# A change to a kernel

A Trainium2 kernel in raw Bass. Each change is traced through the code before it is run; then its result is given, and at the end why.

## The inputs

From the reference program:

~~~python
D_MODEL = 2048
BATCH = 1
SEQ = 256
DEPTH = 1
CHUNK = 64
HEAD_DIM = 64
A_Q_HEADS = D_MODEL // 2 // HEAD_DIM
A_KV_HEADS = A_Q_HEADS // 8
A_GROUP = A_Q_HEADS // A_KV_HEADS
A_WINDOW = 128
A_WINDOW_CHUNKS = A_WINDOW // CHUNK
B_HEADS = D_MODEL // 2 // HEAD_DIM
B_LEFT_CHUNKS = 8
B_REL_CLIP = 256
T5_BUCKETS = 32
T5_MAX_DIST = 128
D_FF = -(-8 * D_MODEL // (3 * 256)) * 256
A_QW = A_Q_HEADS * HEAD_DIM
A_KVW = A_KV_HEADS * HEAD_DIM
B_W = B_HEADS * HEAD_DIM
IN_COLS = A_QW + 2 * A_KVW + 3 * B_W + 2 * D_MODEL
EPS = 1e-6
NEG = -1e30
kernel_name = 'hybrid_swa_sink_chunk_relbias_block'
_drawn_inputs = setup_inputs
def setup_inputs(seed: int = 0) -> dict:
    key = jax.random.key(seed)
    ks = jax.random.split(key, 17)
    def nrm(k, shape, scale):
        return jax.random.normal(k, shape, jnp.float32) * scale
    return {
        'x': nrm(ks[0], (BATCH, SEQ, D_MODEL), 1.0),
        'norm_mix_g': 1.0 + nrm(ks[1], (DEPTH, D_MODEL), 0.02),
        'w_in': nrm(ks[2], (DEPTH, D_MODEL, IN_COLS), D_MODEL ** -0.5),
        'q_norm_a': 1.0 + nrm(ks[3], (DEPTH, HEAD_DIM), 0.02),
        'k_norm_a': 1.0 + nrm(ks[4], (DEPTH, HEAD_DIM), 0.02),
        'sink_a': nrm(ks[5], (DEPTH, A_Q_HEADS), 1.0),
        't5_bias': nrm(ks[6], (T5_BUCKETS, A_Q_HEADS), 0.3),
        'q_norm_b': 1.0 + nrm(ks[7], (DEPTH, HEAD_DIM), 0.02),
        'k_norm_b': 1.0 + nrm(ks[8], (DEPTH, HEAD_DIM), 0.02),
        'rel_bias_b': nrm(ks[9], (DEPTH, B_HEADS, 2 * B_REL_CLIP + 1), 0.3),
        'w_branch_a': nrm(ks[10], (DEPTH, A_QW, D_MODEL), A_QW ** -0.5),
        'w_branch_b': nrm(ks[11], (DEPTH, B_W, D_MODEL), B_W ** -0.5),
        'w_out': nrm(ks[12], (DEPTH, D_MODEL, D_MODEL), D_MODEL ** -0.5),
        'norm_ffn_g': 1.0 + nrm(ks[13], (DEPTH, D_MODEL), 0.02),
        'w_ffn_gate': nrm(ks[14], (DEPTH, D_MODEL, D_FF), D_MODEL ** -0.5),
        'w_ffn_up': nrm(ks[15], (DEPTH, D_MODEL, D_FF), D_MODEL ** -0.5),
        'w_ffn_down': nrm(ks[16], (DEPTH, D_FF, D_MODEL), D_FF ** -0.5),
    }
def setup_inputs(seed=0):
    import zlib
    import numpy as np
    out = dict(_drawn_inputs(seed))
    spreads = {}
    factors = {'norm_mix_g': 8.0,
     'q_norm_a': 8.0,
     'k_norm_a': 8.0,
     'sink_a': 8.0,
     'q_norm_b': 8.0,
     'k_norm_b': 8.0,
     'norm_ffn_g': 3.788}
    for name, (base, spread) in spreads.items():
        noise = np.random.default_rng([zlib.crc32(name.encode()), seed]).standard_normal(out[name].shape)
        drawn = base * np.exp(spread * noise) if base else spread * noise
        out[name] = __import__('jax').numpy.asarray(drawn.astype(out[name].dtype))
    for name, factor in factors.items():
        out[name] = (out[name] * factor).astype(out[name].dtype)
    return out
~~~

## The kernel

This version passes the check below. Parts that the changes do not touch are left out, as marked.

~~~python
from contextlib import ExitStack
import numpy as np
import concourse.bass as bass
from concourse import mybir
F32 = mybir.dt.float32
F32R = mybir.dt.float32r
ACT = mybir.ActivationFunctionType
ALU = mybir.AluOpType
AX = mybir.AxisListType
P = 128
COLS = 512
GROUP = COLS // P
HD = 64
PIECE_KT = 2
CHUNK_KT = 4
RAW_SLOTS = 4
SPLIT_SLOTS = 4
BIAS_SLOTS = 4
FF_BLOCKS = 4
EPS = 1e-6
NEG = -1e30
REL = 384
ORIGIN = 255
class Job:
    def __init__(self, kind, n, weight, row0, col0, cols, kts, lhs, kt0, pair):
        self.kind = kind
# ... lines 27 to 30 left out
        self.lhs, self.kt0 = lhs, kt0
# ... lines 32 to 34 left out
        self.set = None
        self.slot = 0
        self.done = 0
        self.prev = self.before = None
# ... lines 39 to 47 left out
        j.set = a.set + (b.set - a.set) * i
    if deep:
        j.prev = stepped(a.prev, b.prev, i, False)
        j.before = stepped(a.before, b.before, i, False)
    return j
def plan(d, qa, kva, qb, dff):
    kt = d // P
    kb = qa // P
    jobs, segments = [], []
    turn = [0]
    def job(kind, n, weight, row0, col0, cols, kts, lhs, kt0, pair=None):
        if pair is None:
            pair = turn[0]
            turn[0] ^= 1
        jobs.append(Job(kind, n, weight, row0, col0, cols, kts, lhs, kt0, pair))
        return jobs[-1]
    b0 = qa + 2 * kva
    ga0 = b0 + 3 * qb
    job("kv", 0, "w_in", 0, qa, 2 * kva, kt, "x", 0)
    for n in range(qa // COLS):
        job("qk", n, "w_in", 0, n * COLS, COLS, kt, "x", 0)
    for n in range(2 * qb // COLS):
        job("qk", n + qa // COLS, "w_in", 0, b0 + n * COLS, COLS, kt, "x", 0)
    for n in range(qb // COLS):
        job("v", n, "w_in", 0, b0 + 2 * qb + n * COLS, COLS, kt, "x", 0)
    for n in range(d // COLS):
        job("ga", n, "w_in", 0, ga0 + n * COLS, COLS, kt, "x", 0)
    loops = []
# ... lines 76 to 81 left out
    turn[0] = 0
# ... lines 83 to 96 left out
    last_of, piece, sets = {}, 0, 0
    for a, j in enumerate(jobs):
        j.piece0 = piece
        piece += j.pieces
        j.prev = jobs[a - 1] if a else None
        j.before = last_of.get(j.pair)
        last_of[j.pair] = j
        if j.kind in ("qk", "kv", "bb", "out", "up"):
            j.set = sets
            sets += 1
    at = 0
    for start, width, count in loops:
        segments.append(jobs[at:start])
        segments.append((jobs[start:start + width], jobs[start + width:start + 2 * width], count))
        at = start + width * count
    segments.append(jobs[at:])
    return jobs, segments
def build(nc, x, norm_mix_g, w_in, q_norm_a, k_norm_a, sink_a, t5_bias, q_norm_b, k_norm_b, rel_bias_b,
          w_branch_a, w_branch_b, w_out, norm_ffn_g, w_ffn_gate, w_ffn_up, w_ffn_down, onehot, out):
    _, S, D = x.shape
    T = S // P
    KT = D // P
    NB = D // COLS
    QA, QB = w_branch_a.shape[1], w_branch_b.shape[1]
    KVA = (w_in.shape[2] - QA - 3 * QB - 2 * D) // 2
    HA = QA // HD
    KVH = KVA // HD
    PAIRS = QA // P
    NATT = 2 * PAIRS
    NH = COLS // HD
    NG = 2 * KT + 4
    HP = P // 2
    assert T == 2 and KVA == P and QA == QB and HA == t5_bias.shape[1] and S == 4 * HD
    jobs, segments = plan(D, QA, KVA, QB, w_ffn_gate.shape[2])
# ... lines 131 to 133 left out
    LAST_DOWN = jobs[-1].done
    with ExitStack() as ctx:
        top = [nc.sbuf_base + (-nc.sbuf_base) % 64]
        def take(nbytes):
            offset = top[0]
            top[0] += nbytes + (-nbytes) % 32
            return offset
        def at(name, shape, dt, offset):
            return nc.alloc_sbuf_tensor_at(name, shape, dt, offset=offset)
        def sb(name, shape, dt=F32):
            return at(name, shape, dt, take(int(np.prod(shape[1:])) * 4))
        def sem(name):
            return ctx.enter_context(nc.semaphore(name))
# ... lines 147 to 149 left out
        xT_hi = sb("xT_hi", [P, KT, S], F32R)
        xT_lo = sb("xT_lo", [P, KT, S], F32R)
# ... lines 152 to 154 left out
        squares = at("squares", [P, T, D], F32, o_oT)
# ... lines 156 to 169 left out
        x_rows = at("x_rows", [P, T, D], F32, o_gate)
# ... lines 171 to 176 left out
        staged = at("staged", [P, T, COLS], F32, o_stage + 2 * T * COLS * 4)
        ident = sb("ident", [P, P])
        mix_rows = sb("mix_rows", [KT, P])
        g_col = sb("g_col", [P, NG])
# ... lines 181 to 184 left out
        x_ss = sb("x_ss", [P, T])
# ... lines 186 to 202 left out
        table = nc.dram_tensor("bias_table_a", [HA, REL], F32, kind="Internal").ap()
        bank = [ctx.enter_context(nc.psum_tensor(f"bank{i}", [P, COLS], F32)) for i in range(8)]
        S_BANK, T_BANK = 4, 6
# ... lines 206 to 210 left out
        x_landed = [sem(f"x_landed{i}") for i in range(NB)]
        mix_landed = sem("mix_landed")
# ... lines 213 to 222 left out
        g_ready = sem("g_ready")
# ... lines 224 to 227 left out
        x_ss_ready = sem("x_ss_ready")
        x_rs_ready = sem("x_rs_ready")
        h_ss_ready = sem("h_ss_ready")
        h_sum_ready = sem("h_sum_ready")
        h_rs_ready = sem("h_rs_ready")
        x_turned = sem("x_turned")
        scaled_ready = sem("scaled_ready")
        scaled_hi = sem("scaled_hi")
        xT_ready = sem("xT_ready")
        heads_ready = sem("heads_ready")
        q_ss_ready = sem("q_ss_ready")
        q_rs_ready = sem("q_rs_ready")
        heads_normed = sem("heads_normed")
        turned = sem("turned")
# ... lines 242 to 261 left out
        mT_ready = sem("mT_ready")
# ... lines 263 to 270 left out
        def evacuated(j):
            return {"qk": lambda: (heads_ready, j.set + 1), "kv": lambda: (heads_ready, j.set + 1),
                    "v": lambda: (v_ready, j.n + 1), "ga": lambda: (ga_ready, j.n + 1),
                    "gb": lambda: (gb_open, T * (j.n + 1)), "ba": lambda: (branch_a_gated, T * (j.n + 1)),
                    "bb": lambda: (branch_b_gated, T * (j.n + 1)), "out": lambda: (h_ready, j.n + 1),
                    "gate": lambda: (gate_ready, T * (j.n + 1)), "up": lambda: (hidden_ready, j.n + 1),
                    "down": lambda: (h_added, j.done + 1)}[j.kind]()
        def staged_for(j):
            return {"qk": lambda: (heads_normed, j.set + 1), "kv": lambda: (heads_normed, j.set + 1),
                    "bb": lambda: (merged, j.n + 1), "out": lambda: (h_ready, j.n + 1),
                    "up": lambda: (hidden_ready, j.n + 1)}[j.kind]()
        def set_read(j):
            return {"qk": lambda: (qk_ready, T * (j.set + 1)), "kv": lambda: (qk_ready, T * (j.set + 1)),
                    "bb": lambda: (mT_ready, T * (j.n + 1)), "out": lambda: (scaled_ready, NB + j.n + 1),
                    "up": lambda: (fT_ready, T * (j.n + 1))}[j.kind]()
        def columns(j):
            return bass.ds(j.n * COLS, COLS) if not isinstance(j.n, int) else slice(j.n * COLS, (j.n + 1) * COLS)
        def groups(n):
            return bass.ds(n * GROUP, GROUP) if not isinstance(n, int) else slice(n * GROUP, (n + 1) * GROUP)
        def tokens(t):
            return slice(t * P, (t + 1) * P)
        def scores_of(tile, e, t):
            return tile[:, e, 0:2 * P] if t else tile[:, e, 2 * P:3 * P]
        def att_step(j, k, ahead):
            a = j.piece0 + k - ATT_PIECE0 - ahead
            return a if a >= 0 and isinstance(j.off, int) else -1
        def run(engine, do_job):
            for segment in segments:
                if isinstance(segment, list):
                    for j in segment:
                        do_job(j)
                else:
                    first, second, count = segment
                    with engine.Fori(0, count) as i:
                        for a, b in zip(first, second):
                            do_job(stepped(a, b, i))
        block = ctx.enter_context(nc.Block())
        @block.sync
        def _(sp):
            x_view = x[0].rearrange("(t p) d -> p t d", p=P)
            out_view = out[0].rearrange("(t p) d -> p t d", p=P)
            def load_chunk(j, q):
                c = j.piece0 // 2 + q
                slot = c % RAW_SLOTS
                if c >= RAW_SLOTS:
                    sp.wait_ge(lo_ready, 2 * (c - RAW_SLOTS) + 2 + j.off)
                w = weights[j.weight]
                rows = slice(j.row0 + q * CHUNK_KT * P, j.row0 + (q + 1) * CHUNK_KT * P)
                src = w[0, rows, bass.ds(j.col0, j.cols)].rearrange("(k p) n -> p k n", p=P)
                dst = raw[:, slot, 0:CHUNK_KT * j.cols].rearrange("p (k n) -> p k n", n=j.cols)
                if c == 0:
                    sp.dma_start(dst[:, 0:PIECE_KT, :], src[:, 0:PIECE_KT, :]).then_inc(first_landed, 16)
                    dst, src = dst[:, PIECE_KT:, :], src[:, PIECE_KT:, :]
                sp.dma_start(dst, src).then_inc(landed[slot], 16)
            def load_bias(i):
                b, n = i % 2, i // 2
                slot = i % BIAS_SLOTS
                if i >= BIAS_SLOTS:
                    sp.wait_ge(scores_read, i - BIAS_SLOTS + 1)
                if b:
                    src, pitch, origin = rel_bias_b, rel_bias_b.shape[2], (rel_bias_b.shape[2] - 1) // 2 - ORIGIN
# ... lines 332 to 335 left out
                for p0, key0, keys in parts:
                    rows = bass.AP(src.tensor, src.offset + 2 * n * pitch + origin + p0 + key0,
                                   [[1, HP], [pitch, 2], [1, keys]])
                    sp.dma_start(bias[p0:p0 + HP, slot, :, key0:key0 + keys], rows).then_inc(bias_landed[slot], 16)
            def do_job(j):
                for q in range(j.pieces // 2):
                    if j.prev is None:
                        cs = slice(q * COLS, (q + 1) * COLS)
                        sp.dma_start(x_rows[:, :, cs], x_view[:, :, cs]).then_inc(x_landed[q], 16)
                    load_chunk(j, q)
                    i = att_step(j, 2 * q, 6)
                    if i >= 0 and i // 2 < NATT:
                        if i == 0:
                            sp.wait_ge(table_stored, 16)
                            sp.wait_ge(masks_ready, 1)
                        load_bias(i // 2)
                if j.kind == "bb" and j.first:
                    sp.wait_ge(o_ready, NATT)
                    sp.dma_start(h[:], x_view).then_inc(h_landed, 16)
            sp.dma_start(mix_rows[:], norm_mix_g[0].rearrange("(k p) -> k p", p=P)).then_inc(mix_landed, 16)
            run(sp, do_job)
            for n in range(NB):
                cs = slice(n * COLS, (n + 1) * COLS)
                sp.wait_ge(h_added, LAST_DOWN - NB + n + 2)
                sp.dma_start(out_view[:, :, cs], h[:, :, cs]).then_inc(out_stored, 16)
            sp.wait_ge(out_stored, 16 * NB)
        @block.gpsimd
        def _(pool):
            steps = [0]
            def in_order(ins):
                steps[0] += 1
                ins.then_inc(pool_step, 1)
                pool.wait_ge(pool_step, steps[0])
            in_order(nc.gpsimd.memset(ident[:], 0.0))
            nc.gpsimd.affine_select(out=ident[:], in_=ident[:], compare_op=ALU.not_equal, fill=1.0, base=0,
                                    pattern=[[-1, P]], channel_multiplier=1).then_inc(ident_ready, 1)
            in_order(nc.gpsimd.memset(minus_half[:], -0.5))
            pool.dma_start(g_rows[0:KT, :], norm_ffn_g[0].rearrange("(k p) -> k p", p=P)).then_inc(g_landed, 16)
            for r, g in enumerate((q_norm_a, k_norm_a, q_norm_b, k_norm_b)):
                pool.dma_start(g_rows[KT + r:KT + r + 1, :],
# ... lines 376 to 379 left out
            def rsqrt(dst, mean, sums, n, width, ready):
                in_order(nc.gpsimd.tensor_scalar(mean, sums, 1.0 / n, EPS, ALU.mult, ALU.add))
                nc.gpsimd.tensor_tensor(dst, mean, minus_half[:, 0:width], ALU.pow).then_inc(ready, 1)
# ... lines 383 to 395 left out
        def _(act):
            A = nc.scalar.activation
            def split_hi(j, k):
                p = j.piece0 + k
                c = p // 2
                if p == 0:
                    act.wait_ge(first_landed, 16)
                else:
                    act.wait_ge(landed[c % RAW_SLOTS], 16 * (c // RAW_SLOTS + 1) + 2 * j.off)
                if p >= SPLIT_SLOTS:
                    act.wait_ge(piece_used, p - SPLIT_SLOTS + 1 + j.off)
                w = PIECE_KT * j.cols
                A(w_hi[:, p % SPLIT_SLOTS, 0:w], raw[:, c % RAW_SLOTS, (p % 2) * w:(p % 2 + 1) * w],
                  ACT.Copy).then_inc(hi_ready, 1)
            def out_of_psum(j, dst, cols, func=ACT.Copy, scale=x_rs):
                for t in range(T):
                    ins = A(dst(t), bank[2 * j.pair + t][:, cols], func, scale=scale[:, t:t + 1])
                return ins
            def scaled_to_hi(n, at_group):
                act.wait_ge(scaled_ready, n + 1)
                A(xT_hi[:, groups(at_group), :].rearrange("p k (t s) -> p t k s", t=T),
                  staged[:].rearrange("p t (k s) -> p t k s", k=GROUP), ACT.Copy).then_inc(scaled_hi, 1)
            def turned_to_hi(j, dst, at_group):
                act.wait_ge(turned, j.set + 1)
                for t in range(T):
                    A(dst[:, groups(at_group), tokens(t)], bank[T_BANK + t][:].rearrange("p (k s) -> p k s", k=GROUP),
                      ACT.Copy).then_inc(rows_hi, 1)
            def turned_to_heads(j):
                act.wait_ge(turned, j.set + 1)
                if j.first:
                    act.wait_ge(g_ready, 4)
                for t in range(T):
                    if j.kind == "kv":
# ... lines 429 to 440 left out
            def follow(j, k):
                if k == 3 and j.kind in ("qk", "kv", "v", "ga", "gb", "gate"):
                    act.wait_ge(piece_used, j.piece0 + j.pieces + j.off)
                if j.kind in ("qk", "kv") and k == 3:
                    if j.set == 0:
                        act.wait_ge(x_rs_ready, 1)
                    else:
                        act.wait_ge(heads_normed, j.set)
                    if j.kind == "qk":
                        out_of_psum(j, lambda t: side_a[:, t, :], slice(0, COLS)).then_inc(heads_ready, 1)
                    else:
                        out_of_psum(j, lambda t: v_a[:, t, :], slice(KVA, 2 * KVA))
                        out_of_psum(j, lambda t: side_a[:, t, 0:KVA], slice(0, KVA)).then_inc(heads_ready, 1)
                if j.kind in ("qk", "kv") and k == 7:
                    turned_to_heads(j)
                if j.kind == "v" and k == 3:
                    act.wait_ge(table_stored, 16)
                    out_of_psum(j, lambda t: v_b[:, t, columns(j)], slice(0, COLS)).then_inc(v_ready, 1)
                if j.kind == "ga" and k == 3:
                    act.wait_ge(x_turned, NB)
                    out_of_psum(j, lambda t: gate_a[:, t, columns(j)], slice(0, COLS)).then_inc(ga_ready, 1)
                if j.kind == "gb" and k == 3:
                    act.wait_ge(ga_ready, NB)
                    if not j.first:
                        act.wait_ge(merged, j.n)
                    for t in range(T):
                        A(gate_a[:, t, columns(j)], gate_a[:, t, columns(j)], ACT.Sigmoid).then_inc(ga_open, 1)
                        A(side_a[:, t, :], bank[2 * j.pair + t][:], ACT.Sigmoid,
                          scale=x_rs[:, t:t + 1]).then_inc(gb_open, 1)
                if j.kind == "bb" and k == 5:
                    turned_to_hi(j, mT_hi, j.n)
                if j.kind == "out" and k == 4:
                    act.wait_ge(h_ready, j.n + 1)
                    if j.n:
                        act.wait_ge(h_ss_ready, T * j.n)
                    for t in range(T):
                        A(side_b[:, t, :], h[:, t, columns(j)], ACT.Square,
                          accum_out=h_ss[:, t, j.n:j.n + 1]).then_inc(h_ss_ready, 1)
                if j.kind == "out" and k == 6:
                    scaled_to_hi(NB + j.n, j.n)
                if j.kind == "gate" and k == 3:
                    if j.first:
                        act.wait_ge(h_rs_ready, 1)
                    else:
                        act.wait_ge(gate_ready, T * j.n)
                    for t in range(T):
                        A(side_a[:, t, :], bank[2 * j.pair + t][:], ACT.Sigmoid,
                          scale=h_rs[:, t:t + 1]).then_inc(gate_open, 1)
                if j.kind == "up" and k == 5:
                    turned_to_hi(j, oT_hi, j.slot)
            def exp_scores(i):
                s = i % 2
                act.wait_ge(top_ready, i + 1)
                for e in range(2):
                    for t in range(T):
                        v = scores_of(prob[:, s], e, t)
                        q = 2 * e + t
                        A(v, v, ACT.Exp, bias=minus_top[:, s, q:q + 1],
                          accum_out=row_sum[:, s, q:q + 1]).then_inc(exp_ready, 1)
                A(sink_exp[:, s, :], sink_gap[:, s, :], ACT.Exp).then_inc(exp_ready, 1)
            def copy_probT(i):
                act.wait_ge(prob_turned, i + 1)
                A(probT[:, i % 2, 0, :], bank[T_BANK][:, 0:3 * P], ACT.Copy).then_inc(probT_ready0, 1)
            def split_o(i):
                act.wait_ge(o_summed, i + 1)
                A(oT_hi[:, (i % 2) * PAIRS + i // 2, :], bank[T_BANK][:, 0:S], ACT.Copy).then_inc(o_hi, 1)
            act.wait_ge(ident_ready, 1)
            A(sink_gap[:, 0, :], ident[:, 0:4], ACT.Copy)
            def do_job(j):
                for k in range(j.pieces):
                    if j.prev is None and k % 2 == 0:
                        scaled_to_hi(k // 2, k // 2)
                    split_hi(j, k)
                    if j.prev is None and k in (5, 7):
                        for q in range(NB):
                            act.wait_ge(x_landed[q], 16)
                        t = (k - 5) // 2
                        A(squares[:, t, :], x_rows[:, t, :], ACT.Square,
                          accum_out=x_ss[:, t:t + 1]).then_inc(x_ss_ready, 1)
                    if j.prev is not None:
                        follow(j.prev, k)
                    a = att_step(j, k, SPLIT_SLOTS)
                    if a >= 0:
                        if a % 2 == 0 and a // 2 < NATT:
                            exp_scores(a // 2)
                        if 1 <= a // 2 <= NATT:
                            (split_o if a % 2 else copy_probT)(a // 2 - 1)
            run(act, do_job)
        @block.vector
        def _(dve):
            V = nc.vector
            steps = [0]
            def in_order(ins):
                steps[0] += 1
                ins.then_inc(dve_step, 1)
                dve.wait_ge(dve_step, steps[0])
            def split_lo(j, k):
                p = j.piece0 + k
                dve.wait_ge(hi_ready, p + 1 + j.off)
                w = PIECE_KT * j.cols
                V.tensor_tensor(w_lo[:, p % SPLIT_SLOTS, 0:w],
                                raw[:, p // 2 % RAW_SLOTS, (p % 2) * w:(p % 2 + 1) * w],
                                w_hi[:, p % SPLIT_SLOTS, 0:w].bitcast(F32), ALU.subtract).then_inc(lo_ready, 1)
            def scale_rows(first_bank, g0, n):
                if n:
                    dve.wait_ge(xT_ready, n)
                for t in range(T):
                    ins = V.tensor_tensor(staged[:, t, :].rearrange("p (k s) -> p k s", k=GROUP),
                                          bank[first_bank + t][:].rearrange("p (k s) -> p k s", k=GROUP),
                                          g_col[:, g0:g0 + GROUP, None].to_broadcast([P, GROUP, P]), ALU.mult)
                ins.then_inc(scaled_ready, 1)
            def scaled_to_lo(n, at_group):
                dve.wait_ge(scaled_hi, n + 1)
                turn = "p k (t s) -> p t k s"
                V.tensor_tensor(xT_lo[:, groups(at_group), :].rearrange(turn, t=T),
                                staged[:].rearrange("p t (k s) -> p t k s", k=GROUP),
                                xT_hi[:, groups(at_group), :].bitcast(F32).rearrange(turn, t=T),
                                ALU.subtract).then_inc(xT_ready, 1)
            def turned_to_lo(dst_hi, dst_lo, at_group, sets_before, ready):
                for t in range(T):
                    dve.wait_ge(rows_hi, T * sets_before + t + 1)
                    V.tensor_tensor(dst_lo[:, groups(at_group), tokens(t)],
                                    bank[T_BANK + t][:].rearrange("p (k s) -> p k s", k=GROUP),
                                    dst_hi[:, groups(at_group), tokens(t)].bitcast(F32),
                                    ALU.subtract).then_inc(ready, 1)
            def head_view(tile, nh):
                return tile[:, :, 0:nh * HD].rearrange("p t (h d) -> p t h d", d=HD)
            def add_to_h(j, ready):
                for t in range(T):
                    ins = V.tensor_tensor(h[:, t, columns(j)], bank[2 * j.pair + t][:], h[:, t, columns(j)], ALU.add)
                ins.then_inc(ready, 1)
            def follow(j, k):
                if k == 3 and j.kind in ("ba", "bb", "out", "up", "down"):
# ... lines 574 to 596 left out
                if j.kind == "ba" and k == 3:
                    if not j.first:
                        dve.wait_ge(merged, j.n)
                    for t in range(T):
                        dve.wait_ge(ga_open, T * j.n + t + 1)
                        V.tensor_tensor(side_b[:, t, :], bank[2 * j.pair + t][:], gate_a[:, t, columns(j)],
                                        ALU.mult).then_inc(branch_a_gated, 1)
                if j.kind == "bb" and k == 3:
                    for t in range(T):
                        dve.wait_ge(gb_open, T * j.n + t + 1)
                        V.tensor_tensor(side_a[:, t, :], bank[2 * j.pair + t][:], side_a[:, t, :],
                                        ALU.mult).then_inc(branch_b_gated, 1)
                    dve.wait_ge(branch_b_gated, T * (j.n + 1))
                    dve.wait_ge(turned, j.set)
                    V.tensor_tensor(staged[:], side_a[:], side_b[:], ALU.add).then_inc(merged, 1)
                if j.kind == "bb" and k == 5:
                    turned_to_lo(mT_hi, mT_lo, j.n, j.n, mT_ready)
                if j.kind == "out":
                    if k == 3:
                        dve.wait_ge(h_landed, 16)
                        add_to_h(j, h_ready)
                    if k == 5:
                        dve.wait_ge(turned, j.set + 1)
                        scale_rows(T_BANK, KT + j.n * GROUP, NB + j.n)
                        if j.n == NB - 1:
                            dve.wait_ge(h_ss_ready, T * NB)
                            V.tensor_reduce(h_sum[:], h_ss[:], AX.X, ALU.add).then_inc(h_sum_ready, 1)
                    if k == 6:
                        scaled_to_lo(NB + j.n, j.n)
                if j.kind == "gate" and k == 3:
                    for t in range(T):
                        dve.wait_ge(gate_open, T * j.n + t + 1)
                        V.scalar_tensor_tensor(side_b[:, t, :], bank[2 * j.pair + t][:], h_rs[:, t:t + 1],
                                               side_a[:, t, :], ALU.mult, ALU.mult).then_inc(gate_ready, 1)
                if j.kind == "up" and k == 3:
                    dve.wait_ge(gate_ready, T * (j.n + 1))
                    dve.wait_ge(turned, j.set)
                    for t in range(T):
                        ins = V.scalar_tensor_tensor(staged[:, t, :], bank[2 * j.pair + t][:], h_rs[:, t:t + 1],
                                                     side_b[:, t, :], ALU.mult, ALU.mult)
                    ins.then_inc(hidden_ready, 1)
                if j.kind == "up" and k == 5:
                    turned_to_lo(oT_hi, oT_lo, j.slot, NB + j.n, fT_ready)
# ... lines 640 to 667 left out
            def softmax_scale(i):
                s = i % 2
                dve.wait_ge(exp_ready, 5 * (i + 1))
                in_order(V.tensor_tensor(denom[:, s, :], row_sum[:, s, :], sink_exp[:, s, :], ALU.add))
                in_order(V.reciprocal(inv[:, s, :], denom[:, s, :]))
                for e in range(2):
                    for t in range(T):
                        v = scores_of(prob[:, s], e, t)
                        V.tensor_scalar(v, v, inv[:, s, 2 * e + t:2 * e + t + 1], None, ALU.mult)\
                            .then_inc(prob_ready, 1)
            def copy_probT(i):
                dve.wait_ge(prob_turned, i + 1)
                V.tensor_copy(probT[:, i % 2, 1, :], bank[T_BANK + 1][:, 0:3 * P]).then_inc(probT_ready1, 1)
            def split_o(i):
                dve.wait_ge(o_hi, i + 1)
                at_kt = (i % 2) * PAIRS + i // 2
                V.tensor_tensor(oT_lo[:, at_kt, :], bank[T_BANK][:, 0:S], oT_hi[:, at_kt, :].bitcast(F32),
                                ALU.subtract).then_inc(o_ready, 1)
            for slot in range(BIAS_SLOTS):
                if slot % 2 == 0:
                    V.memset(bias[0:HP, slot, :, 0:2 * HD], NEG)
                    V.memset(bias[HP:P, slot, :, 0:HD], NEG)
                ins = V.memset(bias[HP:P, slot, :, 3 * HD:], NEG)
            ins.then_inc(masks_ready, 1)
            dve.wait_ge(g_turned, 1)
            V.tensor_copy(g_col[:, 0:KT], bank[0][:, 0:KT]).then_inc(g_ready, 1)
            dve.wait_ge(g_ready, 1)
            def do_job(j):
                for k in range(j.pieces):
                    if j.prev is None and k % 2 == 0:
                        g = k // 2
                        dve.wait_ge(x_turned, g + 1)
                        scale_rows(4 + 2 * (g % 2), g * GROUP, g)
                        scaled_to_lo(g, g)
                    split_lo(j, k)
                    if j.prev is None and k == 6:
                        dve.wait_ge(table_made, 1)
                        V.tensor_copy(g_col[:, KT:NG], bank[2][:, REL:REL + NG - KT]).then_inc(g_ready, 1)
                        V.tensor_copy(table_sb[:], bank[2][0:HA, 0:REL]).then_inc(table_copied, 1)
                        dve.wait_ge(g_ready, 2)
                        for b in range(2):
                            V.tensor_scalar(gq[:, b:b + 1], g_col[:, 2 * KT + 2 * b:2 * KT + 2 * b + 1],
                                            float(HD) ** -0.5, None, ALU.mult).then_inc(g_ready, 1)
                    if j.prev is not None:
                        follow(j.prev, k)
                    a = att_step(j, k, SPLIT_SLOTS - 1)
                    if a >= 0:
                        if a % 2 == 0:
                            if a // 2 < NATT:
                                softmax_top(a // 2)
                            if 2 <= a // 2 <= NATT + 1:
                                split_o(a // 2 - 2)
                        else:
                            if 1 <= a // 2 <= NATT:
                                copy_probT(a // 2 - 1)
                            if a // 2 < NATT:
                                softmax_scale(a // 2)
# ... lines 725 to 728 left out
        @block.tensor
        def _(pe):
            M = nc.tensor.matmul
            turn = nc.tensor.transpose
            def turn_x(g):
                pe.wait_ge(x_landed[g], 16)
                if g >= 2:
                    pe.wait_ge(scaled_ready, g - 1)
                for t in range(T):
                    for c in range(GROUP):
                        ins = turn(bank[4 + 2 * (g % 2) + t][:, c * P:(c + 1) * P],
                                   x_rows[:, t, g * COLS + c * P:g * COLS + (c + 1) * P], ident[:])
                ins.then_inc(x_turned, 1)
            def turn_set(j):
                pe.wait_ge(*staged_for(j))
                src = h[:, :, columns(j)] if j.kind == "out" else staged
                for t in range(T):
                    for g in range(KVH if j.kind == "kv" else GROUP):
                        ins = turn(bank[T_BANK + t][:, g * P:(g + 1) * P], src[:, t, g * P:(g + 1) * P], ident[:])
                ins.then_inc(turned, 1)
            def scores(i):
                b, n = i % 2, i // 2
                if i == 0:
                    pe.wait_ge(qk_ready, T * (3 * PAIRS // GROUP + 1))
                else:
                    pe.wait_ge(scores_read, i)
                for t in (1, 0):
                    for e in range(2):
                        rows = slice(e * HD, (e + 1) * HD)
                        keys = slice(0, (t + 1) * P)
                        k = qT[rows, 2 * PAIRS + n, keys] if b else kT_a[rows, 2 * n // (HA // KVH), keys]
                        dst = bank[S_BANK + e][:, 0:2 * P] if t else bank[S_BANK + e][:, 2 * P:3 * P]
                        ins = M(dst, qT[rows, b * PAIRS + n, tokens(t)], k, start=True, stop=True)
                ins.then_inc(scores_ready, 1)
            def turn_probs(i):
                pe.wait_ge(prob_ready, 4 * (i + 1))
                if i:
                    pe.wait_ge(o_ready, i)
                for e in range(2):
                    for c in range(3):
                        cs = slice(c * P, (c + 1) * P)
                        ins = turn(bank[T_BANK + e][:, cs], prob[:, i % 2, e, cs], ident[:])
                ins.then_inc(prob_turned, 1)
            def values(i):
                b, n = i % 2, i // 2
                pe.wait_ge(probT_ready0, i + 1)
                pe.wait_ge(probT_ready1, i + 1)
                if i == 0:
                    pe.wait_ge(v_ready, QB // COLS)
                for e in range(2):
                    rows = slice(e * HD, (e + 1) * HD)
# ... lines 780 to 782 left out
                    M(bank[T_BANK][rows, 0:P], keys0, part[2], start=True, stop=True)
                    M(bank[T_BANK][rows, P:2 * P], keys0, part[0], start=True, stop=False)
                    ins = M(bank[T_BANK][rows, P:2 * P], keys1, part[1], start=False, stop=True)
                ins.then_inc(o_summed, 1)
            def operand_ready(j, kt):
                g = kt // GROUP
                if j.prev is None:
                    pe.wait_ge(xT_ready, g + 1)
                if j.kind == "ba" and j.first and g == 0:
                    pe.wait_ge(o_ready, NATT)
                if j.kind == "out" and j.first:
                    pe.wait_ge(mT_ready, T * (g + 1))
                if j.kind == "gate" and j.first:
                    pe.wait_ge(xT_ready, NB + g + 1)
                if j.kind == "down" and j.first:
                    pe.wait_ge(fT_ready, T * (j.row0 // COLS + g + 1))
            def multiply(j, k):
                p = j.piece0 + k
                hi, lo = lhs[j.lhs]
                pe.wait_ge(lo_ready, p + 1 + j.off)
                for q in range(PIECE_KT):
                    kt = k * PIECE_KT + q
                    if kt % GROUP == 0:
                        operand_ready(j, kt)
                    w = slice(q * j.cols, (q + 1) * j.cols)
                    for t in range(T):
                        sums = bank[2 * j.pair + t][:, 0:j.cols]
                        x_hi, x_lo = hi[:, j.kt0 + kt, tokens(t)], lo[:, j.kt0 + kt, tokens(t)]
                        M(sums, x_hi, w_hi[:, p % SPLIT_SLOTS, w], start=kt == 0, stop=False)
                        M(sums, x_lo, w_hi[:, p % SPLIT_SLOTS, w], start=False, stop=False)
                        ins = M(sums, x_hi, w_lo[:, p % SPLIT_SLOTS, w], start=False, stop=kt == j.kts - 1)
                ins.then_inc(piece_used, 1)
            pe.wait_ge(ident_ready, 1)
            turn_x(0)
            pe.wait_ge(mix_landed, 16)
            turn(bank[0][:, 0:KT], mix_rows[:], ident[0:KT, 0:KT]).then_inc(g_turned, 1)
            turn_x(1)
            pe.wait_ge(g_ready, 1)
            def do_job(j):
                if j.before is not None:
                    pe.wait_ge(*evacuated(j.before))
                elif j.pair == 1:
                    pe.wait_ge(table_copied, 1)
                for k in range(j.pieces):
                    a = att_step(j, k, 0)
                    if a >= 0 and a % 2 == 0 and a // 2 < NATT:
                        scores(a // 2)
                    multiply(j, k)
                    if j.prev is None and k in (0, 2):
                        turn_x(k // 2 + 2)
                    if j.prev is None and k == 5:
                        pe.wait_ge(g_landed, 16 * 5)
                        pe.wait_ge(t5_landed, 32)
                        turn(bank[2][:, REL:REL + NG - KT], g_rows[:], ident[0:NG - KT, 0:NG - KT])
                        M(bank[2][0:HA, 0:REL], t5[:], t5_hot[:], start=True, stop=True).then_inc(table_made, 1)
                    if j.prev is not None and j.prev.set is not None:
                        if k == (4 if j.prev.kind in ("qk", "kv") else 1):
                            turn_set(j.prev)
                        if k == j.pieces - 1:
                            pe.wait_ge(*set_read(j.prev))
                    if a >= 0 and 1 <= a // 2 <= NATT:
                        (values if a % 2 else turn_probs)(a // 2 - 1)
            run(pe, do_job)
_INS = ["x", "norm_mix_g", "w_in", "q_norm_a", "k_norm_a", "sink_a", "t5_bias", "q_norm_b", "k_norm_b", "rel_bias_b",
        "w_branch_a", "w_branch_b", "w_out", "norm_ffn_g", "w_ffn_gate", "w_ffn_up", "w_ffn_down"]
def t5_one_hot(buckets=32, max_dist=128):
    rel = np.arange(REL) - ORIGIN
    nb = buckets // 2
    exact = nb // 2
    n = np.abs(rel)
    large = exact + (np.log(np.maximum(n, 1) / exact) / np.log(max_dist / exact) * (nb - exact)).astype(np.int32)
    bucket = (rel > 0) * nb + np.where(n < exact, n, np.minimum(large, nb - 1))
    return (np.arange(buckets)[:, None] == bucket[None, :]).astype(np.float32)
def kernel(**inputs):
# ... lines 857 to 860 left out
    for name in _INS + ["onehot"]:
        a = t5_one_hot() if name == "onehot" else np.ascontiguousarray(inputs[name])
        arrays[f"in_{name}"] = a
        args.append(nc.dram_tensor(f"in_{name}", a.shape, mybir.dt.from_np(a.dtype), kind="ExternalInput").ap())
    out = nc.dram_tensor("out", inputs["x"].shape, F32, kind="ExternalOutput").ap()
# ... lines 866 to 869 left out
~~~

## The check

Each version is built for the chip and then run in the instruction-level simulator with its race detector on. The run must end, and the outputs must be finite and agree with the reference within bounds. A version can fail by a data race, a semaphore race, a deadlock, NaN or inf, wrong values, a read of memory that it has not written, or a refusal by the build. The simulator fills memory that was never written with NaN and refuses most reads of bytes that still belong to an earlier tile.

## Change 1, to the kernel above

~~~diff
--- before.py
+++ after.py
@@ -63,9 +63,10 @@
         return jobs[-1]
     b0 = qa + 2 * kva
     ga0 = b0 + 3 * qb
-    job("kv", 0, "w_in", 0, qa, 2 * kva, kt, "x", 0)
     for n in range(qa // COLS):
         job("qk", n, "w_in", 0, n * COLS, COLS, kt, "x", 0)
+        if n == 0:
+            job("kv", 0, "w_in", 0, qa, 2 * kva, kt, "x", 0)
     for n in range(2 * qb // COLS):
         job("qk", n + qa // COLS, "w_in", 0, b0 + n * COLS, COLS, kt, "x", 0)
     for n in range(qb // COLS):
@@ -103,7 +104,7 @@
         last_of[j.pair] = j
         if j.kind in ("qk", "kv", "bb", "out", "up"):
             j.set = sets
-            sets += 1
+            sets += j.kind != "out"
     at = 0
     for start, width, count in loops:
         segments.append(jobs[at:start])
@@ -231,8 +232,7 @@
         h_sum_ready = sem("h_sum_ready")
         h_rs_ready = sem("h_rs_ready")
         x_turned = sem("x_turned")
-        scaled_ready = sem("scaled_ready")
-        scaled_hi = sem("scaled_hi")
+        gained_hi = sem("gained_hi")
         xT_ready = sem("xT_ready")
         heads_ready = sem("heads_ready")
         q_ss_ready = sem("q_ss_ready")
@@ -281,7 +281,7 @@
                     "up": lambda: (hidden_ready, j.n + 1)}[j.kind]()
         def set_read(j):
             return {"qk": lambda: (qk_ready, T * (j.set + 1)), "kv": lambda: (qk_ready, T * (j.set + 1)),
-                    "bb": lambda: (mT_ready, T * (j.n + 1)), "out": lambda: (scaled_ready, NB + j.n + 1),
+                    "bb": lambda: (mT_ready, T * (j.n + 1)), "out": lambda: (xT_ready, KT // 2 + 2 * (j.n + 1)),
                     "up": lambda: (fT_ready, T * (j.n + 1))}[j.kind]()
         def columns(j):
             return bass.ds(j.n * COLS, COLS) if not isinstance(j.n, int) else slice(j.n * COLS, (j.n + 1) * COLS)
@@ -339,9 +339,6 @@
                     sp.dma_start(bias[p0:p0 + HP, slot, :, key0:key0 + keys], rows).then_inc(bias_landed[slot], 16)
             def do_job(j):
                 for q in range(j.pieces // 2):
-                    if j.prev is None:
-                        cs = slice(q * COLS, (q + 1) * COLS)
-                        sp.dma_start(x_rows[:, :, cs], x_view[:, :, cs]).then_inc(x_landed[q], 16)
                     load_chunk(j, q)
                     i = att_step(j, 2 * q, 6)
                     if i >= 0 and i // 2 < NATT:
@@ -352,7 +349,6 @@
                 if j.kind == "bb" and j.first:
                     sp.wait_ge(o_ready, NATT)
                     sp.dma_start(h[:], x_view).then_inc(h_landed, 16)
-            sp.dma_start(mix_rows[:], norm_mix_g[0].rearrange("(k p) -> k p", p=P)).then_inc(mix_landed, 16)
             run(sp, do_job)
             for n in range(NB):
                 cs = slice(n * COLS, (n + 1) * COLS)
@@ -411,10 +407,14 @@
                 for t in range(T):
                     ins = A(dst(t), bank[2 * j.pair + t][:, cols], func, scale=scale[:, t:t + 1])
                 return ins
-            def scaled_to_hi(n, at_group):
-                act.wait_ge(scaled_ready, n + 1)
-                A(xT_hi[:, groups(at_group), :].rearrange("p k (t s) -> p t k s", t=T),
-                  staged[:].rearrange("p t (k s) -> p t k s", k=GROUP), ACT.Copy).then_inc(scaled_hi, 1)
+            def gained_to_hi(first_bank, kt0, g0, pair0):
+                for i in range(GROUP // 2):
+                    act.wait_ge(x_turned, pair0 + i + 1)
+                    for c in range(2):
+                        kt = 2 * i + c
+                        ins = A(xT_hi[:, kt0 + kt, :], bank[first_bank + i][:, c * S:(c + 1) * S], ACT.Copy,
+                                scale=g_col[:, g0 + kt:g0 + kt + 1])
+                    ins.then_inc(gained_hi, 1)
             def turned_to_hi(j, dst, at_group):
                 act.wait_ge(turned, j.set + 1)
                 for t in range(T):
@@ -457,7 +457,7 @@
                     act.wait_ge(table_stored, 16)
                     out_of_psum(j, lambda t: v_b[:, t, columns(j)], slice(0, COLS)).then_inc(v_ready, 1)
                 if j.kind == "ga" and k == 3:
-                    act.wait_ge(x_turned, NB)
+                    act.wait_ge(x_turned, KT // 2)
                     out_of_psum(j, lambda t: gate_a[:, t, columns(j)], slice(0, COLS)).then_inc(ga_ready, 1)
                 if j.kind == "gb" and k == 3:
                     act.wait_ge(ga_ready, NB)
@@ -476,8 +476,8 @@
                     for t in range(T):
                         A(side_b[:, t, :], h[:, t, columns(j)], ACT.Square,
                           accum_out=h_ss[:, t, j.n:j.n + 1]).then_inc(h_ss_ready, 1)
-                if j.kind == "out" and k == 6:
-                    scaled_to_hi(NB + j.n, j.n)
+                if j.kind == "out" and k == 5:
+                    gained_to_hi(T_BANK, j.n * GROUP, KT + j.n * GROUP, KT // 2 + 2 * j.n)
                 if j.kind == "gate" and k == 3:
                     if j.first:
                         act.wait_ge(h_rs_ready, 1)
@@ -504,19 +504,26 @@
             def split_o(i):
                 act.wait_ge(o_summed, i + 1)
                 A(oT_hi[:, (i % 2) * PAIRS + i // 2, :], bank[T_BANK][:, 0:S], ACT.Copy).then_inc(o_hi, 1)
+            x_view = x[0].rearrange("(t p) d -> p t d", p=P)
+            act.dma_start(mix_rows[:], norm_mix_g[0].rearrange("(k p) -> k p", p=P)).then_inc(mix_landed, 16)
+            for q in range(NB):
+                cs = slice(q * COLS, (q + 1) * COLS)
+                act.dma_start(x_rows[:, :, cs], x_view[:, :, cs]).then_inc(x_landed[q], 16)
             act.wait_ge(ident_ready, 1)
             A(sink_gap[:, 0, :], ident[:, 0:4], ACT.Copy)
             def do_job(j):
                 for k in range(j.pieces):
+                    split_hi(j, k)
                     if j.prev is None and k % 2 == 0:
-                        scaled_to_hi(k // 2, k // 2)
-                    split_hi(j, k)
-                    if j.prev is None and k in (5, 7):
+                        if k == 0:
+                            act.wait_ge(g_ready, 1)
+                        g = k // 2
+                        gained_to_hi(4 + 2 * (g % 2), g * GROUP, g * GROUP, 2 * g)
+                    if j.prev is jobs[0] and k < T:
                         for q in range(NB):
                             act.wait_ge(x_landed[q], 16)
-                        t = (k - 5) // 2
-                        A(squares[:, t, :], x_rows[:, t, :], ACT.Square,
-                          accum_out=x_ss[:, t:t + 1]).then_inc(x_ss_ready, 1)
+                        A(squares[:, k, :], x_rows[:, k, :], ACT.Square,
+                          accum_out=x_ss[:, k:k + 1]).then_inc(x_ss_ready, 1)
                     if j.prev is not None:
                         follow(j.prev, k)
                     a = att_step(j, k, SPLIT_SLOTS)
@@ -541,21 +548,15 @@
                 V.tensor_tensor(w_lo[:, p % SPLIT_SLOTS, 0:w],
                                 raw[:, p // 2 % RAW_SLOTS, (p % 2) * w:(p % 2 + 1) * w],
                                 w_hi[:, p % SPLIT_SLOTS, 0:w].bitcast(F32), ALU.subtract).then_inc(lo_ready, 1)
-            def scale_rows(first_bank, g0, n):
-                if n:
-                    dve.wait_ge(xT_ready, n)
-                for t in range(T):
-                    ins = V.tensor_tensor(staged[:, t, :].rearrange("p (k s) -> p k s", k=GROUP),
-                                          bank[first_bank + t][:].rearrange("p (k s) -> p k s", k=GROUP),
-                                          g_col[:, g0:g0 + GROUP, None].to_broadcast([P, GROUP, P]), ALU.mult)
-                ins.then_inc(scaled_ready, 1)
-            def scaled_to_lo(n, at_group):
-                dve.wait_ge(scaled_hi, n + 1)
-                turn = "p k (t s) -> p t k s"
-                V.tensor_tensor(xT_lo[:, groups(at_group), :].rearrange(turn, t=T),
-                                staged[:].rearrange("p t (k s) -> p t k s", k=GROUP),
-                                xT_hi[:, groups(at_group), :].bitcast(F32).rearrange(turn, t=T),
-                                ALU.subtract).then_inc(xT_ready, 1)
+            def gained_to_lo(first_bank, kt0, g0, pair0):
+                for i in range(GROUP // 2):
+                    dve.wait_ge(gained_hi, pair0 + i + 1)
+                    for c in range(2):
+                        kt = 2 * i + c
+                        ins = V.scalar_tensor_tensor(xT_lo[:, kt0 + kt, :], bank[first_bank + i][:, c * S:(c + 1) * S],
+                                                     g_col[:, g0 + kt:g0 + kt + 1],
+                                                     xT_hi[:, kt0 + kt, :].bitcast(F32), ALU.mult, ALU.subtract)
+                    ins.then_inc(xT_ready, 1)
             def turned_to_lo(dst_hi, dst_lo, at_group, sets_before, ready):
                 for t in range(T):
                     dve.wait_ge(rows_hi, T * sets_before + t + 1)
@@ -616,13 +617,10 @@
                         dve.wait_ge(h_landed, 16)
                         add_to_h(j, h_ready)
                     if k == 5:
-                        dve.wait_ge(turned, j.set + 1)
-                        scale_rows(T_BANK, KT + j.n * GROUP, NB + j.n)
+                        gained_to_lo(T_BANK, j.n * GROUP, KT + j.n * GROUP, KT // 2 + 2 * j.n)
                         if j.n == NB - 1:
                             dve.wait_ge(h_ss_ready, T * NB)
                             V.tensor_reduce(h_sum[:], h_ss[:], AX.X, ALU.add).then_inc(h_sum_ready, 1)
-                    if k == 6:
-                        scaled_to_lo(NB + j.n, j.n)
                 if j.kind == "gate" and k == 3:
                     for t in range(T):
                         dve.wait_ge(gate_open, T * j.n + t + 1)
@@ -694,12 +692,10 @@
             dve.wait_ge(g_ready, 1)
             def do_job(j):
                 for k in range(j.pieces):
+                    split_lo(j, k)
                     if j.prev is None and k % 2 == 0:
                         g = k // 2
-                        dve.wait_ge(x_turned, g + 1)
-                        scale_rows(4 + 2 * (g % 2), g * GROUP, g)
-                        scaled_to_lo(g, g)
-                    split_lo(j, k)
+                        gained_to_lo(4 + 2 * (g % 2), g * GROUP, g * GROUP, 2 * g)
                     if j.prev is None and k == 6:
                         dve.wait_ge(table_made, 1)
                         V.tensor_copy(g_col[:, KT:NG], bank[2][:, REL:REL + NG - KT]).then_inc(g_ready, 1)
@@ -732,16 +728,27 @@
             turn = nc.tensor.transpose
             def turn_x(g):
                 pe.wait_ge(x_landed[g], 16)
-                if g >= 2:
-                    pe.wait_ge(scaled_ready, g - 1)
-                for t in range(T):
-                    for c in range(GROUP):
-                        ins = turn(bank[4 + 2 * (g % 2) + t][:, c * P:(c + 1) * P],
-                                   x_rows[:, t, g * COLS + c * P:g * COLS + (c + 1) * P], ident[:])
-                ins.then_inc(x_turned, 1)
+                for i in range(GROUP // 2):
+                    if g >= 2:
+                        pe.wait_ge(xT_ready, 2 * (g - 2) + i + 1)
+                    for c in range(2):
+                        for t in range(T):
+                            col = g * COLS + (2 * i + c) * P
+                            ins = turn(bank[4 + 2 * (g % 2) + i][:, c * S + t * P:c * S + (t + 1) * P],
+                                       x_rows[:, t, col:col + P], ident[:])
+                    ins.then_inc(x_turned, 1)
             def turn_set(j):
                 pe.wait_ge(*staged_for(j))
-                src = h[:, :, columns(j)] if j.kind == "out" else staged
+                if j.kind == "out":
+                    for i in range(GROUP // 2):
+                        for c in range(2):
+                            for t in range(T):
+                                col = j.n * COLS + (2 * i + c) * P
+                                ins = turn(bank[T_BANK + i][:, c * S + t * P:c * S + (t + 1) * P],
+                                           h[:, t, col:col + P], ident[:])
+                        ins.then_inc(x_turned, 1)
+                    return
+                src = staged
                 for t in range(T):
                     for g in range(KVH if j.kind == "kv" else GROUP):
                         ins = turn(bank[T_BANK + t][:, g * P:(g + 1) * P], src[:, t, g * P:(g + 1) * P], ident[:])
@@ -786,20 +793,20 @@
                 ins.then_inc(o_summed, 1)
             def operand_ready(j, kt):
                 g = kt // GROUP
-                if j.prev is None:
-                    pe.wait_ge(xT_ready, g + 1)
                 if j.kind == "ba" and j.first and g == 0:
                     pe.wait_ge(o_ready, NATT)
                 if j.kind == "out" and j.first:
                     pe.wait_ge(mT_ready, T * (g + 1))
                 if j.kind == "gate" and j.first:
-                    pe.wait_ge(xT_ready, NB + g + 1)
+                    pe.wait_ge(xT_ready, KT // 2 + 2 * (g + 1))
                 if j.kind == "down" and j.first:
                     pe.wait_ge(fT_ready, T * (j.row0 // COLS + g + 1))
             def multiply(j, k):
                 p = j.piece0 + k
                 hi, lo = lhs[j.lhs]
                 pe.wait_ge(lo_ready, p + 1 + j.off)
+                if j.prev is None:
+                    pe.wait_ge(xT_ready, k + 1)
                 for q in range(PIECE_KT):
                     kt = k * PIECE_KT + q
                     if kt % GROUP == 0:
@@ -813,9 +820,9 @@
                         ins = M(sums, x_hi, w_lo[:, p % SPLIT_SLOTS, w], start=False, stop=kt == j.kts - 1)
                 ins.then_inc(piece_used, 1)
             pe.wait_ge(ident_ready, 1)
-            turn_x(0)
             pe.wait_ge(mix_landed, 16)
             turn(bank[0][:, 0:KT], mix_rows[:], ident[0:KT, 0:KT]).then_inc(g_turned, 1)
+            turn_x(0)
             turn_x(1)
             pe.wait_ge(g_ready, 1)
             def do_job(j):
@@ -828,8 +835,8 @@
                     if a >= 0 and a % 2 == 0 and a // 2 < NATT:
                         scores(a // 2)
                     multiply(j, k)
-                    if j.prev is None and k in (0, 2):
-                        turn_x(k // 2 + 2)
+                    if j.prev is None and k in (1, 3):
+                        turn_x((k - 1) // 2 + 2)
                     if j.prev is None and k == 5:
                         pe.wait_ge(g_landed, 16 * 5)
                         pe.wait_ge(t5_landed, 32)
~~~

### Trace

**Step 1. The diff in order.**
- `plan`: the kv job moves between qk 0 and qk 1. An "out" job no longer advances `sets`.
- Semaphores: `scaled_ready` and `scaled_hi` go, `gained_hi` comes. `set_read` of "out" becomes `(xT_ready, KT // 2 + 2 * (j.n + 1))`.
- sync: the `x_rows` and `mix_rows` loads leave this queue.
- scalar: `gained_to_hi` replaces `scaled_to_hi` (reads PSUM and `g_col`, writes `xT_hi`). The ga wait becomes `KT // 2`. "out" runs at k == 5. The loads are issued here. `split_hi` comes first. Squares move to the job after `jobs[0]`.
- vector: `gained_to_lo` replaces `scale_rows` and `scaled_to_lo`; `split_lo` comes first.
- tensor: `turn_x` and the "out" branch of `turn_set` put two k-tiles by both token tiles in one bank. There is an `xT_ready` wait per piece, and `turn_x` is called after k = 1 and 3.

**Step 2. Job order and numbering.** QA = 1024, so the order is qk0, kv, qk1, qk2..qk5 with sets 0..6 and pairs 0,1,0,... Does anything printed need kv first? `evacuated` uses `j.set + 1`, as does `staged_for`. `scores(0)` waits for `T * (3*8//4 + 1)` = 14, which is seven sets at two each, so all of them. Job 0 now has 512 columns: chunk 0 goes as tiles 0:2 (`first_landed`) and 2:4 (`landed[0]`). Piece 1 reads offset w = 1024 after `landed[0]` >= 16, which matches. Job 1, pair 1, waits for `table_copied`, which guards bank 2. The gpsimd part and the vector head normalisation that consume the sets are left out, and so is most of `turned_to_heads`; they are not guessed at.

**Step 3. Set numbers after "out".** The bb jobs are sets 7..10, so `turned` reaches 11. The four out jobs all carry set 11, and their transposes now return before `ins.then_inc(turned, 1)`. The first up has set 11: vector waits `turned` >= 11 before writing `staged`, and scalar waits for 12 after its turn. A second up has 12 and 13. The counts agree. `rows_hi` uses `NB + j.n` and has no out contribution.

**Step 4. Start-up.** scalar issues `mix_rows` and four x loads, each x load with its own `x_landed[q]`. A DMA issued from ACT is legal. tensor waits `mix_landed`, transposes into bank 0 and increments `g_turned`. Vector copies to `g_col[:, 0:KT]` and increments `g_ready`. Scalar reads `g_col` only after `act.wait_ge(g_ready, 1)`, and tensor waits for it before bank 0 is overwritten. That closes the first read of `g_col`.

**Step 5. Job 0 by hand.** Could the reordered loops block?
- k=0: scalar splits piece 0, waits `x_turned` 1 and 2, reads banks 4 and 5, and takes `gained_hi` to 2. Vector splits, then takes `xT_ready` to 2. tensor multiplies piece 0 at `xT_ready` >= 1.
- k=1: tensor needs `xT_ready` 2, then `turn_x(2)` waits for 1 and 2 and writes banks 4 and 5.
- k=2: the g=1 pairs need `x_turned` 3 and 4, already made; tensor needs `xT_ready` 3.
- k=3: tensor needs 4, then `turn_x(3)` waits for 3 and 4 and writes banks 6 and 7.
- k=4: scalar's split of piece 4 needs `piece_used` 1. `x_turned` 5 and 6 come after k=1.
- k=6: the split needs `piece_used` 3, and `x_turned` 7 and 8 follow multiply(3). Vector then waits `table_made`, sent after multiply(5), which needs `xT_ready` 6 from k=4.

Multiply(7) needs `xT_ready` 8. There is no cycle. Piece k holds k-tiles 2k and 2k+1, exactly pair k, so the removed wait in `operand_ready` is covered.

**Step 6. Bank conflicts.** Each pair owns one bank. Scalar finishes both halves before `gained_hi`, vector reads the bank after it, and tensor rewrites it only after the matching `xT_ready`. While vector reads bank 4, scalar is on bank 5. The PSUM page of the Trainium skill warns that any two engines on one bank and quadrant collide; the semaphores go bank by bank. Vector lost its `x_turned` wait, but `gained_hi` follows scalar's own wait on it, so order is transitive. Each transpose fills its own 128 columns and nothing accumulates there.

**Step 7. Operands and values.** Bank columns `c*S + t*P` hold k-tile c, tokens t, so `[c*S:(c+1)*S]` is [128, 256], matching `xT_hi[:, kt, :]`. The gain is a [P, 1] scale, indexed by the same k-tile. Scalar writes rounded bank*g; vector computes bank*g minus hi. `scalar_tensor_tensor` has one PSUM tensor input and one SBUF input, within the one-PSUM-input limit. Only rounding differs from the old path.

**Step 8. Squares.** `j.prev is jobs[0]` selects job 1 at k = 0 and 1, from a plain list if the left-out loops start later, as their gating and FFN uses suggest. They precede `follow` at k == 3, which waits `x_rs_ready`. `x_ss_ready` still gets two increments. `x_rows` is overwritten by `gate_a` only in ga, after `x_turned` >= 8 and after scalar's own squares. What else lies over `squares` before job 1 is left out.

**Step 9. "out" phase.** For n=0, tensor turns after multiply(1) of the next job, on `h_ready` 1. Vector adds at k=3; its splits there need only `piece_used` of earlier pieces, so it can run ahead. Scalar at k=5 needs `piece_used` for the next job's pieces 0 and 1, then `x_turned` 9 and 10. Vector's k=5 split precedes its wait on `gained_hi` 9 and 10, and raises `xT_ready` to 10. tensor at its last piece waits 8 + 2 = 10. For n=3, the end value is 16. The first gate waits 10, 12, 14, 16 at kt 0, 4, 8, 12; the 16 falls at k=6, while vector delivers at k=5. Closed.

Are `g_col[:, KT:]` and old `xT` safe? Scalar waited `g_ready` 4 in `turned_to_heads`, and vector waited for 2. The last x reads by tensor precede `x_turned` 9 in its in-order matmul stream. Banks 6 and 7 were released by `set_read` of bb, then of each out.

**Step 10. Staged and removed names.** x and h rows no longer pass through `staged`, so the waits dropped with it protect nothing there. No printed line still names `scaled_ready` or `scaled_hi`. Banks 6 and 7 are free for the first `turn_set` at k=4 of job 1, since multiply(7) of job 0 waited `xT_ready` 8.

**Step 11. Weighing.** No fault follows from the printed lines. The riskiest new access is `turn_x(2)` rewriting banks 4 and 5, closed by `pe.wait_ge(xT_ready, 2 * (g - 2) + i + 1)`. The remaining risk is the left-out head code, which might depend on kv being first. The forecast is a pass.

Verdict before the run: it passes the check (chance of passing: 86 in 100).

### Result

The version passed the check. It also gave the right result on a Trainium2 chip.

## Why change 1 passed

A near version deadlocked:

~~~text
DeadlockException: Deadlock detected!
simulate(): machine quiescent with 23 timeline(s) still parked — deadlock:
  core 0 I-3497: parked on SemWait { wait: SyncWait { sync_type: semaphore, id: 143, ant_name: Some("turned"), wait_mode: sem_ge_reg, wait_value: None, wait_reg: Some("DVE_tmp_3494") }, receive_overhead_ns: 7 }
  core 0 I-434: parked on SemWait { wait: SyncWait { sync_type: semaphore, id: 106, ant_name: Some("lo_ready"), wait_mode: sem_ge_reg, wait_value: None, wait_reg: Some("SP_tmp_431") }, receive_overhead_ns: 0 }
[cut]
~~~

From that version to this one:

~~~diff
--- before.py
+++ after.py
@@ -105,5 +105,5 @@
         if j.kind in ("qk", "kv", "bb", "out", "up"):
             j.set = sets
-            sets += 1
+            sets += j.kind != "out"
     at = 0
     for start, width, count in loops:
~~~

The easiest break is the `turned` count. After the change `turn_set` for an "out" job increments `x_turned` and returns before `ins.then_inc(turned, 1)`. The seven qk/kv sets and four bb sets therefore bring `turned` to 11, and the "out" jobs add nothing.

`sets += j.kind != "out"` keeps the numbering in step. The "out" jobs and the first up all get set 11. Vector's `dve.wait_ge(turned, j.set)` is met at 11, and scalar's `j.set + 1` is met at 12, after the up transposes.

With `sets += 1` the "out" jobs take 11 to 14 and the first up takes 15. Vector waits for 15 while `turned` stands at 11. The next increment comes only from tensor's `turn_set` of that up job, which waits for `hidden_ready`, sent by vector after this wait. That is a cycle. The message agrees: vector is parked on `turned`, with its value in register `DVE_tmp_3494`; the number itself is not printed and comes from the code. The SP wait on `lo_ready` is likely the consequence, since vector no longer splits pieces.

The deciding rule, that a semaphore wait is met only by increments actually issued, comes from the code and is confirmed by the message. The chip run also gave the right result.

The trace in hindsight. The forecast was right. Step 3 decided it: 11 increments, "out" jobs at set 11, first up at 11.

Two side remarks are false. Step 8 says `x_rows` is "overwritten by `gate_a` only in ga": the gb branch writes `gate_a` too, later, after `ga_ready`. Step 9 says vector's splits "need only `piece_used`": `split_lo` waits on `hi_ready`, and `split_hi` behind it also waits on `landed`. Neither changes a conclusion.

Step 8's segment remark is a guess. It and steps 2 and 9 rest partly on left-out lines: the `squares` overlap, the head code and `turned_to_heads`. The pass settles kv's new place and these doubts for this run. Step 11 ranked `turn_x(2)` as riskiest, not the set numbering.

To carry over. When a job kind stops incrementing a semaphore whose wait values come from a build-time counter, recount that counter for the next kind still waiting on it, here the first up after the "out" jobs.
